# A change to a kernel

A Trainium2 kernel in raw Bass. Each change is traced through the code before it is run; then its result is given, and at the end why.

## The inputs

From the reference program:

~~~python
D_MODEL = 1024
BATCH = 1
SEQ = 1024
DEPTH = 1
GRID_W = 64
CTX_LEN = 256
D_MIX = D_MODEL
F_WIDTH = D_MIX // 4
N_FGROUPS = 4
FGROUP_DIM = F_WIDTH // N_FGROUPS
SSD_WIDTH = D_MIX - F_WIDTH
SSD_HEAD_DIM = 64
SSD_HEADS = SSD_WIDTH // SSD_HEAD_DIM
SSD_GROUPS = 4
HEADS_PER_GROUP = SSD_HEADS // SSD_GROUPS
D_STATE = 128
BC_WIDTH = SSD_GROUPS * D_STATE
CONV_DIM = SSD_WIDTH + 2 * BC_WIDTH
D_CONV = 7
CHUNK = 128
XBC_OFF = F_WIDTH + SSD_WIDTH
IN_WIDTH = XBC_OFF + CONV_DIM + 2 * SSD_HEADS
D_FF = -(-8 * D_MODEL // (3 * 256)) * 256
N_MOD = 6
EPS = 1e-6
DEPTH_2 = 2
N_MIXERS = 2
N_ATTN_LAYERS = (DEPTH_2 + 1) // 2
N_POOL_LAYERS = DEPTH_2 // 2
N_HEADS = 16
QK_NOPE_DIM = 64
QK_ROPE_DIM = 32
V_HEAD_DIM = 64
Q_LORA_RANK = 256
KV_LORA_RANK = 128
ROPE_THETA = 10000.0
Q_BLOCK = 128
POOL_WINDOWS = (2, 4, 8, 16)
N_POOL_GROUPS = 4
POOL_GROUP_DIM = D_MODEL // N_POOL_GROUPS
N_EXPERT_GROUPS = 8
EXPERTS_PER_GROUP = 8
TOP_K_IN_GROUP = 2
D_EXPERT = 256
LN_EPS = 1e-5
def setup_inputs(seed=0):
    out = dict(first_inputs(seed))
    for name, value in second_inputs(seed + 1).items():
        if name != "x":
            out[name + "_2"] = value
    return out
def setup_inputs(seed=0):
    import zlib
    import numpy as np
    out = dict(_drawn_inputs(seed))
    spreads = {}
    factors = {'ctx': 3.363,
     'b_ada': 2.746,
     'conv_b': 6.462,
     'd_skip': 7.714,
     'mla_q_norm_2': 8.0,
     'mla_kv_norm_2': 8.0,
     'pool_b_2': 3.255,
     'moe_b_grp_2': 21.82,
     'moe_b_exp_2': 24.087}
    for name, (base, spread) in spreads.items():
        noise = np.random.default_rng([zlib.crc32(name.encode()), seed]).standard_normal(out[name].shape)
        drawn = base * np.exp(spread * noise) if base else spread * noise
        out[name] = __import__('jax').numpy.asarray(drawn.astype(out[name].dtype))
    for name, factor in factors.items():
        out[name] = (out[name] * factor).astype(out[name].dtype)
    return out
~~~

## The kernel

This version passes the check below. Parts that the changes do not touch are left out, as marked.

~~~python
from contextlib import ExitStack
import numpy as np
import concourse.bass as bass
from concourse import mybir
F32 = mybir.dt.float32
F32R = mybir.dt.float32r
I32 = mybir.dt.int32
U32 = mybir.dt.uint32
BF16 = mybir.dt.bfloat16
ALU = mybir.AluOpType
ACT = mybir.ActivationFunctionType
AX = mybir.AxisListType
ds = bass.ds
P = 128
L = 1024
D = 1024
LC = 256
NT = L // P
NTC = LC // P
# ... lines 20 to 23 left out
HD = 64
NH = 12
NG = 4
HPG = NH // NG
# ... lines 28 to 49 left out
TURNS = (10, 11, 0, 12, 1, 13, 2, 14, 3, 4, 5, 6, 7, 8, 9, 15)
# ... lines 51 to 58 left out
C_ID, C_UP, C_LO, C_SUP, C_NEG, C_IOTA, C_TOK, C_CB, C_SB, C_FREQ = 0, 128, 256, 384, 512, 640, 768, 784, 912, 1040
# ... lines 60 to 67 left out
COL_GSSD, COL_QN, COL_KVN, COL_CB, COL_LN = 32, 38, 40, 41, 41 + NCV
# ... lines 69 to 120 left out
def modulation(nc, K, A):
    NTT = NT + NTC
    with ExitStack() as ctx:
        def sb(n, s, d=F32):
            return ctx.enter_context(nc.sbuf_tensor("ada_" + n, s, d))
# ... lines 126 to 133 left out
        mm, ev, tr, ok = K.sem("ada_mm"), K.sem("ada_ev"), K.sem("ada_tr"), K.sem("ada_ok")
# ... lines 135 to 140 left out
        with nc.Block() as block:
# ... lines 142 to 163 left out
            def _(pe):
# ... lines 165 to 178 left out
                last.then_inc(tr, 1)
# ... lines 180 to 193 left out
            def _(dve):
# ... lines 195 to 205 left out
                dve.wait_ge(tr, 1)
# ... lines 207 to 214 left out
def normed_to_feature_major(nc, K, tag, norm, jobs):
# ... lines 216 to 218 left out
    tr, ev_v, ev_a = K.sem(tag + "_tr"), K.sem(tag + "_ev_v"), K.sem(tag + "_ev_a")
    def bank(g):
        return K.ps[g % NBK]
    with nc.Block() as block:
        @block.scalar
        def _(act):
            for g, (k, t0, t, n, dst, A_, B_) in enumerate(groups):
                if g % 2 == 1:
                    act.wait_ge(tr, g + 1)
                    act.activation(dst[:, k, t * P:(t + n) * P], bank(g)[:, 0:n * P], ACT.Identity,
                                   scale=A_[:, k:k + 1], bias=B_[:, k:k + 1]).then_inc(ev_a, 1)
        @block.vector
        def _(dve):
            for g, (k, t0, t, n, dst, A_, B_) in enumerate(groups):
                if g % 2 == 0:
                    dve.wait_ge(tr, g + 1)
                    dve.tensor_scalar(dst[:, k, t * P:(t + n) * P], bank(g)[:, 0:n * P],
                                      A_[:, k:k + 1], B_[:, k:k + 1], ALU.mult, ALU.add).then_inc(ev_v, 1)
        @block.tensor
        def _(pe):
            for g, (k, t0, t, n, dst, A_, B_) in enumerate(groups):
                if g >= NBK:
                    pe.wait_ge(ev_v if g % 2 == 0 else ev_a, (g - NBK) // 2 + 1)
# ... lines 242 to 244 left out
                last.then_inc(tr, 1)
def projection_weights(K):
    flat = K.XF[:, :, :].rearrange("p a b -> p (a b)")
    K.wz = flat[:, 0:6 * L].rearrange("p (k n) -> p k n", k=KD)
    K.wu = flat[:, 6 * L:8 * L].rearrange("p (k n) -> p k n", k=KD)
    K.late = [flat[:, 10 * L:12 * L], flat[:, 12 * L:14 * L]]
    K.z_in, K.u_in, K.dt_in, K.g_in = (K.sem("pj_" + n) for n in ("z_in", "u_in", "dt_in", "g_in"))
# ... lines 252 to 258 left out
def projections(nc, K, A):
    w_dram = A["w_in"][0].rearrange("(k p) n -> p k n", p=P)
    XF, XFc, HT, HTc, ZT = K.XF, K.XFc, K.HT, K.HTc, K.ZT
    V = XF[:, 10:14, :].rearrange("p a b -> p (a b)").rearrange("p (t n) -> p t n", n=512)
    HH, HHc, HL, HLc = K.HH, K.HHc, K.HL, K.HLc
    ps = K.ps
# ... lines 265 to 267 left out
    with ExitStack() as ctx:
        def sb(n, s, d=F32):
            return ctx.enter_context(nc.sbuf_tensor("pj_" + n, s, d))
# ... lines 271 to 302 left out
        b_in, l_mm, l_ev, l_tr, l_br, l_bv = (K.sem("pj_l" + n) for n in ("bin", "mm", "ev", "tr", "br", "bv"))
        l_in = [K.sem(f"pj_lin{s}") for s in range(2)]
        modT, l_ok, one = sb("modT", [P, 16]), K.sem("pj_lok"), sb("one", [P, P])
        ident = K.cst[:, C_ID:C_ID + P]
        GATES = [(K.G1, 0, 1, 0, 6), (K.G1, 1, 1, 1, 7), (K.G2, 0, 2, 2, 6), (K.G2, 1, 2, 3, 7)]
        with nc.Block() as block:
            @block.sync
            def _(sp):
                def store_gate(n):
                    c, w = Z[n // NT]
                    sp.wait_ge(z_ev, n + 1)
                    sp.dma_start(K.zrow[:, n % NT, c:c + w], gate[n % 2][:, 0:w]).then_inc(z_out[n % 2], 16)
# ... lines 315 to 317 left out
                sp.dma_start(K.dskip[:, :], A["d_skip"].to_broadcast([P, NH])).then_inc(s_in, 16)
# ... lines 319 to 514 left out
            def _(pool):
                pool.memset(dT, 0.0).then_inc(dt_zero, 1)
                pool.memset(one[:, :], 1.0).then_inc(zero, 1)
# ... lines 518 to 523 left out
            def _(dve):
# ... lines 525 to 567 left out
                for n, (G, h, r, j, bank) in enumerate(GATES):
# ... lines 569 to 609 left out
def ssd(nc, K, A):
    XF, XFc, TOK, ps, cst = K.XF, K.XFc, K.TOK, K.ps, K.cst
    Y = XF[:, 0:6, :].rearrange("p a b -> p (a b)").rearrange("p (t n) -> p t n", n=SW)
    K.Y = Y
    ident = cst[:, C_ID:C_ID + P]
    xfc = XFc[:, :, :].rearrange("p a b -> p (a b)")
    NTT = NT + NTC
    fwd = [NT + c for c in range(NTC)] + list(range(NT))
    bwd = [NT + c for c in reversed(range(NTC))] + list(reversed(range(NT)))
    units = [(d, (fwd, bwd)[d][i]) for i in range(NTT) for d in range(2)]
    NU, NUC = len(units), 2 * NTC
    turns = [(NT + c, c) for c in range(NTC)] + [(t, t) for t in range(NTC, NT)] + [(t, t) for t in range(NTC)]
    def slot(t):
        return t - NT if t >= NT else t
    with ExitStack() as ctx:
        def sb(n, s, d=F32):
# ... lines 626 to 642 stand in the diff
            return a[:, t, d * NH:(d + 1) * NH].unsqueeze(2).to_broadcast([P, NH, n])
        def xi(u):
            return u - NUC
        K.v_back, K.z_back = K.sem("sd_vback"), K.sem("sd_zback")
        with nc.Block() as block:
# ... lines 648 to 654 stand in the diff
                    t, sl = turns[n]
                    if n >= 2:
                        pe.wait_ge(ev_a, n - 1)
                        pe.wait_ge(ev_v, n - 1)
                    for f in range(10):
                        last = pe.transpose(ps[3 * (n % 2) + f // 4][:, (f % 4) * P:(f % 4 + 1) * P], feat(t, f), ident)
# ... lines 661 to 679 stand in the diff
                    if u >= 1:
                        pe.wait_ge(st_v, u)
                    for g in range(NG):
                        last = pe.matmul(ps[6 + g // 2][:, (g % 2) * 192:(g % 2) * 192 + 192], TOK[:, slot(t), SW + g * P:SW + (g + 1) * P],
                                         XW[u % 2][:, :, :].rearrange("p h e -> p (h e)")[:, g * 192:(g + 1) * 192], start=True, stop=True)
                    last.then_inc(st_mm, 1)
                    if u < NUC:
                        return
                    pe.wait_ge(st_v, u - 1)
                    if xi(u) >= 1:
                        pe.wait_ge(yo_v, xi(u))
                    for g in range(NG):
                        last = pe.matmul(ps[4 + g // 2][:, (g % 2) * 192:(g % 2) * 192 + 192], feat(t, 10 + g),
                                         Hs[d][:, g * 192:(g + 1) * 192], start=True, stop=True)
                    last.then_inc(yo_mm, 1)
                    pe.wait_ge(m_ok, xi(u) + 1)
                    pe.wait_ge(xd_ok, xi(u) + 1)
# ... lines 697 to 703 stand in the diff
                pe.wait_ge(pre, 5)
                pe.wait_ge(one, 1)
# ... lines 706 to 711 stand in the diff
                    to_tokens(n)
                pe.wait_ge(ev_a, NTT)
                pe.wait_ge(ev_v, NTT)
                for u in range(NUC, NU + 1):
                    if u < NU:
                        stage_a(u)
                    if u > NUC:
                        stage_b(u - 1)
            @block.scalar
            def _(act):
                act.activation(W[:, 0, :], K.alog[:, :], ACT.Exp).then_inc(pre_a, 1)
                act.wait_ge(pre, 2)
                act.activation(ecs[:, :, :], dA[:, :, :], ACT.Exp)
                act.drain()
                act.activation(ecs[:, :, :], ecs[:, :, :], ACT.Ln, bias=1.0).then_inc(pre_a, 1)
                def to_tokens(n):
                    act.wait_ge(tr, n + 1)
                    for b in range(2):
                        last = act.activation(TOK[:, turns[n][1], b * 512:(b + 1) * 512], ps[3 * (n % 2) + b][:, :], ACT.Copy)
                    last.then_inc(ev_a, 1)
                for n in range(NT):
                    to_tokens(n)
                act.wait_ge(ready, 2)
                act.activation(ecs[:, :, :], cs[:, :, :], ACT.Exp)
                act.activation(W[:, :, :], W[:, :, :], ACT.Exp)
                act.activation(Eend[:, :, :], Eend[:, :, :], ACT.Exp).then_inc(pre_a, 1)
# ... lines 738 to 747 stand in the diff
                for d in range(2):
                    last = pool.memset(Hs[d][:, :], 0.0)
                pool.drain()
# ... lines 751 to 768 stand in the diff
                    h3 = Hs[d][:, :].rearrange("p (h e) -> p h e", e=HD)
                    pool.tensor_tensor(h3, h3, per_head(Eend, d, t, HD), ALU.mult).then_inc(dec, 1)
                    if u >= NUC:
                        pool.wait_ge(yo_v, xi(u) + 1)
                        pool.wait_ge(yd_v, xi(u) + 1)
                        pool.tensor_tensor(Y[:, t, :], Y[:, t, :], tmp[:, :], ALU.add).then_inc(y2, 1)
            @block.vector
            def _(dve):
                n24 = [P, NTT, 24]
                dve.tensor_tensor(dt[:, :, :], K.dtr[:, :, :], K.dtb[:, :].unsqueeze(1).to_broadcast(n24), ALU.add).then_inc(pre, 1)
                dve.wait_ge(pre, 1)
                dve.scalar_tensor_tensor(out=dA[:, :, :], in0=dt[:, :, :], scalar=-1.0, in1=dt[:, :, :],
                                         op0=ALU.mult, op1=ALU.min).then_inc(pre, 1)
                dve.wait_ge(pre, 2)
                dve.tensor_single_scalar(dt[:, :, :], dt[:, :, :], 0.0, ALU.max).then_inc(pre, 1)
                dve.wait_ge(pre_a, 2)
                dve.wait_ge(pre, 3)
                dve.tensor_tensor(dt[:, :, :], dt[:, :, :], ecs[:, :, :], ALU.add).then_inc(pre, 1)
                dve.wait_ge(pre, 4)
                dve.scalar_tensor_tensor(out=dA[:, :, :], in0=dt[:, :, :], scalar=-1.0,
                                         in1=W[:, 0, :].unsqueeze(1).to_broadcast(n24), op0=ALU.mult, op1=ALU.mult).then_inc(pre, 1)
                def to_tokens(n):
                    dve.wait_ge(tr, n + 1)
                    dve.tensor_copy(TOK[:, turns[n][1], 1024:1280], ps[3 * (n % 2) + 2][:, 0:256]).then_inc(ev_v, 1)
                for n in range(NT):
                    to_tokens(n)
                dve.wait_ge(csmm, 1)
# ... lines 796 to 817 stand in the diff
                    dve.wait_ge(dec, u + 1)
                    for b in range(2):
                        last = dve.tensor_tensor(Hs[d][:, b * 384:(b + 1) * 384], ps[6 + b][:, 0:384], Hs[d][:, b * 384:(b + 1) * 384], ALU.add)
                    last.then_inc(st_v, 1)
                def stage_b(u):
                    d, t = units[u]
# ... lines 824 to 830 stand in the diff
                        dve.wait_ge(y2, xi(u))
                    for b in range(2):
                        last = dve.tensor_tensor(tmp[:, b * 384:(b + 1) * 384].rearrange("p (h e) -> p h e", e=HD),
                                                 ps[4 + b][:, 0:384].rearrange("p (h e) -> p h e", e=HD),
                                                 ecs[:, t, d * NH + 6 * b:d * NH + 6 * b + 6].unsqueeze(2).to_broadcast([P, 6, HD]), ALU.mult)
                    last.then_inc(yo_v, 1)
                    state(u)
                    dve.wait_ge(yd_mm, xi(u) + 1)
                    for b in range(2):
                        last = dve.tensor_tensor(Y[:, t, b * 384:(b + 1) * 384], ps[2 + b][:, 0:384], Y[:, t, b * 384:(b + 1) * 384], ALU.add)
                    last.then_inc(yd_v, 1)
                for u in range(NUC):
# ... lines 843 to 845 left out
                dve.wait_ge(ev_a, NTT)
                for t in range(NT):
                    last = dve.tensor_tensor(Y[:, t, :].rearrange("p (h e) -> p h e", e=HD), TOK[:, t, 0:SW].rearrange("p (h e) -> p h e", e=HD),
                                             K.dskip[:, :].unsqueeze(2).to_broadcast([P, NH, HD]), ALU.mult)
                last.then_inc(ready, 1)
                for u in range(NUC, NU + 1):
                    if u < NU:
                        stage_a(u)
                    if u > NUC:
                        stage_b(u - 1)
def mixer_output(nc, K, A):
    Y, ZT, V, HT, X, ps = K.Y, K.ZT, K.V, K.HT, K.X, K.ps
# ... lines 858 to 860 left out
    with ExitStack() as ctx:
        def sb(n, s, d=F32):
            return ctx.enter_context(nc.sbuf_tensor("mo_" + n, s, d))
# ... lines 864 to 877 left out
        (wo_in, four, gat, sq, sqd, rt, inv, nrm, tr, eva, evv, f_ev, mm, cpy, sq2, var2, rt2, fin, addd) = (K.sem("mo_" + n) for n in (
            "woin", "four", "gat", "sq", "sqd", "rt", "inv", "nrm", "tr", "eva", "evv", "fev", "mm", "cpy", "sq2", "var2", "rt2", "fin", "addd"))
        dft_dram = A["dft"].rearrange("e (t p) c k -> (e t) p (c k)", p=P)
        K.x_out = [K.sem(f"mo_xout{t}") for t in range(NT)]
        with nc.Block() as block:
# ... lines 883 to 900 left out
            def _(pe):
# ... lines 902 to 910 left out
                for g in range(2 * NJ):
                    j, half = g // 2, g % 2
                    if g >= 4:
                        pe.wait_ge(eva if g % 2 == 0 else evv, (g - 4) // 2 + 1)
# ... lines 915 to 917 left out
                    last.then_inc(tr, 1)
                pe.wait_ge(f_ev, 4)
                pe.wait_ge(eva, NJ)
                pe.wait_ge(evv, NJ)
# ... lines 922 to 945 left out
            def _(act):
# ... lines 947 to 955 left out
                def split(n):
# ... lines 957 to 961 left out
                    if k >= 2:
                        act.wait_ge(eva if q == 0 else evv, k - 1)
# ... lines 964 to 975 left out
                for g in range(0, 2 * NJ, 2):
                    act.wait_ge(tr, g + 1)
                    act.activation(HT[:, 2 + g // 2, 0:512], ps[4 + g % 4][:, :], ACT.Identity,
                                   scale=K.cols[:, COL_GSSD + g // 2:COL_GSSD + g // 2 + 1], bias=0.0).then_inc(eva, 1)
# ... lines 980 to 1001 left out
            def _(dve):
                dve.wait_ge(K.z_back, 16)
                for t in range(NT):
                    dve.tensor_tensor(Y[:, t, :], Y[:, t, :], ZT[:, t, :], ALU.mult).then_inc(gat, 1)
# ... lines 1006 to 1012 left out
                def split(n):
# ... lines 1014 to 1018 left out
                    if q == 1 and k >= 2:
                        dve.wait_ge(evv, k - 1)
                    dve.tensor_tensor(w_lo[n % 4], wo[:, k, :], w_hi[n % 4].bitcast(F32), ALU.subtract)
                    dve.tensor_tensor(m_lo[n % 4], HT[:, k, q * 512:(q + 1) * 512], m_hi[n % 4].bitcast(F32), ALU.subtract).then_inc(s_lo, 1)
                for g in range(1, 2 * NJ, 2):
                    if g in (5, 7):
                        split((g - 5) // 2)
                    dve.wait_ge(tr, g + 1)
                    dve.tensor_scalar(HT[:, 2 + g // 2, 512:1024], ps[4 + g % 4][:, :],
                                      K.cols[:, COL_GSSD + g // 2:COL_GSSD + g // 2 + 1], None, ALU.mult).then_inc(evv, 1)
# ... lines 1029 to 1070 left out
def gate_up(nc, K, A, xreg, xreg_r):
    ps, X = K.ps, K.X
# ... lines 1073 to 1075 left out
    with ExitStack() as ctx:
        def sb(n, s, d=F32):
            return ctx.enter_context(nc.sbuf_tensor("gu_" + n, s, d))
# ... lines 1079 to 1107 left out
        K.gu_silud = silud
# ... lines 1109 to 1128 left out
        with nc.Block() as block:
# ... lines 1130 to 1156 left out
            def _(pe):
                keep_busy(pe, K, 7, 2)
                def turn(g):
# ... lines 1160 to 1165 left out
                    last.then_inc(tr, 1)
# ... lines 1167 to 1198 left out
            def _(act):
                act.wait_ge(var, 1)
                act.activation(rs[:, :], ss[:, :], ACT.Sqrt).then_inc(root, 1)
                def evict(g):
                    k, h = tile_group(g)
                    act.wait_ge(tr, g + 1)
                    act.activation(hi[g // 4][:, k % 4, :], turned_bank(g), ACT.Identity, scale=K.A2[:, k:k + 1],
                                   bias=K.B2[:, k:k + 1]).then_inc(b_hi, 1)
                    if g // 4 != 1:
                        act.activation(full_of(g), turned_bank(g), ACT.Identity, scale=K.A2[:, k:k + 1], bias=K.B2[:, k:k + 1]).then_inc(full, 1)
# ... lines 1209 to 1214 left out
                def split(u, i):
# ... lines 1216 to 1219 left out
                    elif u == 0 and i == 2:
                        act.wait_ge(tr, 16)
# ... lines 1222 to 1398 left out
    K.dn_raw = [xreg[:, 6 * D + s * D:6 * D + (s + 1) * D].rearrange("p (a n) -> p a n", n=512) for s in (2, 3, 0, 1)]
    K.dn_in = [K.sem(f"dn_r{s}") for s in range(NRAW)]
# ... lines 1401 to 1412 left out
    ps, X = K.ps, K.X
# ... lines 1414 to 1417 left out
        def sb(n, s, d=F32):
            return ctx.enter_context(nc.sbuf_tensor("dn_" + n, s, d))
        ops = [sb(f"op{s}", [P, 4, 512], F32R) for s in range(NSLOT)]
        raw = K.dn_raw
        K.dn_extra = extra = sb("extra", [P, NRAW, 512])
# ... lines 1423 to 1601 left out
def first_block(nc, K, A, lasting):
    K.midrow = nc.dram_tensor("midrow", [P, 7, NPAIR, 512], F32).ap()
    with ExitStack() as ctx, ExitStack() as x_ctx, ExitStack() as h_ctx:
        def right(stack, n, s, d=F32, line=32):
            return stack.enter_context(nc.sbuf_tensor(n, s, d, side="right", align_bytes=line))
        K.x_ss = right(ctx, "x_ss", [P, NT])
        K.G1, K.G2 = right(ctx, "G1", [P, D], line=LINE), right(ctx, "G2", [P, D])
# ... lines 1609 to 1611 left out
        K.HH = [h.rearrange("p (k n) -> p k n", k=KD) for h in half]
        K.HHc = high[:, KD * 512:KD * 512 + KD * LC].rearrange("p (k n) -> p k n", k=KD)
        xreg = right(x_ctx, "x1", [P, 10 * D])
        K.XC = xreg[:, :].rearrange("p (t n) -> p t n", n=D)
        K.X = K.XC[:, 0:NT, :]
        K.ZT = xreg[:, 0:NT * SW].rearrange("p (t n) -> p t n", n=SW)
        K.V = xreg[:, NT * SW:NT * SW + NT * 512].rearrange("p (t n) -> p t n", n=512)
        with ExitStack() as under:
            low = right(under, "h1r", [P, 10 * D], F32R)
        K.HL = low[:, 0:KD * L].rearrange("p (k t) -> p k t", t=L)
        K.HLc = low[:, KD * L:KD * L + KD * LC].rearrange("p (k t) -> p k t", t=LC)
        hreg = right(h_ctx, "h1", [P, 10 * D])
        K.HT = hreg[:, 0:KD * L].rearrange("p (k t) -> p k t", t=L)
        K.HTc = hreg[:, KD * L:KD * L + KD * LC].rearrange("p (k t) -> p k t", t=LC)
        K.TOK = hreg[:, :].rearrange("p (t n) -> p t n", n=SW + 512)
        K.hraw = hreg[:, :]
        with ExitStack() as ssd_ctx:
# ... lines 1629 to 1632 left out
            K.XF = ssd_ctx.enter_context(nc.sbuf_tensor("XF", [P, NCV, L], F32, align_bytes=LINE))
# ... lines 1634 to 1649 left out
        K.X = lasting.enter_context(nc.sbuf_tensor("x2", [P, NT, D], F32, align_bytes=LINE))[:, :, :]
# ... lines 1651 to 1657 left out
    K.wq_hi, K.wq_lo = ([[None, None] for s in range(2)] for n in range(2))
    K.wk_hi, K.wk_lo = [None, None], [None, None]
# ... lines 1660 to 1664 left out
        K.wk_hi[s], K.wk_lo[s] = place(2, 64), place(2, 64)
    K.CKV_hi, K.CKV_lo = place(1, L)[:, 0, :], place(1, L)[:, 0, :]
    K.CQ_hi = place(2, L)
# ... lines 1668 to 1690 left out
        last = pool.tensor_tensor(lo, x[:, :, :], hi.bitcast(F32), ALU.subtract)
    return last
def latents(nc, K, A):
    X, HT, ps, cst = K.X, K.HT, K.ps, K.cst
# ... lines 1695 to 1699 left out
        def sb(n, s, d=F32):
            return ctx.enter_context(nc.sbuf_tensor("la_" + n, s, d))
# ... lines 1702 to 1710 left out
        (w_in, p_in, pr, tr0, ev0, mm, ev, sq, var, rt, rc, nm, rope, sins, tr, eva, evv, vmm, ve, one) = (K.sem("la_" + n) for n in (
            "w_in", "p_in", "pr", "tr0", "ev0", "mm", "ev", "sq", "var", "rt", "rc", "nm", "rope", "sins", "tr", "eva", "evv", "vmm", "ve", "one"))
# ... lines 1713 to 1890 left out
    ps, cst = K.ps, K.cst
# ... lines 1892 to 1896 left out
        def sb(n, s, d=F32):
            return ctx.enter_context(nc.sbuf_tensor("at_" + n, s, d))
# ... lines 1899 to 1909 left out
        (m_ok, w_ok, item, q_ev, k_ev, mx, ex, tT, tv, ta, pv, rs_ok, rb_ok, rt, ov, rope) = (K.sem("at_" + n) for n in (
            "mask", "wok", "item", "qev", "kev", "mx", "ex", "tT", "tv", "ta", "pv", "rsok", "rbok", "rt", "ov", "rope"))
# ... lines 1912 to 2127 left out
    OF, X, ps, HT = K.HT, K.X, K.ps, K.VV
# ... lines 2129 to 2131 left out
        def sb(n, s, d=F32):
            return ctx.enter_context(nc.sbuf_tensor("ao_" + n, s, d))
# ... lines 2134 to 2279 left out
        def sb(n, s, d=F32):
            return ctx.enter_context(nc.sbuf_tensor("mla_" + n, s, d))
# ... lines 2282 to 2285 left out
        K.CQ = ctx.enter_context(nc.sbuf_tensor("mla_CQ", [P, 2, L], F32, align_bytes=LINE))
        K.CKV = sb("CKV", [P, L])
        K.KT = [[sb(f"KT{s}{w}", [P, L]) for w in range(2)] for s in range(2)]
        K.CS = [sb(f"CS{w}", [P, L]) for w in range(2)]
        K.VV = sb("VV", [P, NT, D])
        K.wo_in = K.sem("mla_wo_in", lasting=True)
        pairs = ExitStack()
        K.wq = [[pairs.enter_context(nc.sbuf_tensor(f"mla_wq{s}{w}", [P, 2, P], F32, side="right")) for w in range(2)] for s in range(2)]
        K.wk = [pairs.enter_context(nc.sbuf_tensor(f"mla_wk{s}", [P, 2, 64], F32, side="right")) for s in range(2)]
# ... lines 2295 to 2300 left out
        K.WO = sb("WO", [P, KD, D])
# ... lines 2302 to 2304 left out
        K.routing = R = routing_buffers(nc, K, "ro0_", (6, 7, 0), ((0, 4), (4, NT - 1), (NT - 1, NT)))
# ... lines 2306 to 2328 left out
    return (K.known_in[KNOWN.index(n)], 64) if n in KNOWN else (K.g_in[n % AHEAD], landed(n))
# ... lines 2330 to 2349 left out
    def sb(n, s, d=F32):
        return R.ctx.enter_context(nc.sbuf_tensor(tag + n, s, d, side="right"))
# ... lines 2352 to 2366 left out
    cst, NR, n, ts = K.cst, 8 + NE, b - a, slice(a, b)
# ... lines 2368 to 2406 left out
    pool.indirect_dma_start(place, None, K.xrow, bass.IndirectOffsetOnAxis(ap=K.GIDX[:, q:q + 1], axis=0),
                            bounds_check=L - 1, oob_is_err=False).then_inc(sem, 16)
def routing(nc, K, A, layer, tag, R):
    ps, cst = K.ps, K.cst
    xe, r_, Ak, AS = R.xe, R.r_, R.Ak, R.AS
    F, ovc = K.F, K.ovc
    with ExitStack() as ctx:
        def sb(n, s, d=F32):
            return ctx.enter_context(nc.sbuf_tensor(tag + n, s, d))
# ... lines 2416 to 2421 left out
        one, before, code, numbers = (sb(n, [P, P], BF16) for n in ("one", "before", "code", "numbers"))
# ... lines 2423 to 2561 left out
    ps, cst, F = K.ps, K.cst, K.F
    with ExitStack() as ctx:
        def sb(n, s, d=F32):
            return ctx.enter_context(nc.sbuf_tensor(tag + n, s, d))
# ... lines 2566 to 2646 left out
def ranked_experts(nc, K, A, layer, tag, ctx, E):
    ps, cst = K.ps, K.cst
    ident = cst[:, C_ID:C_ID + P]
    hr, place = K.hreg, K.place
    NW, NG, NY = len(TURNS), 4, 3
# ... lines 2652 to 2664 left out
    def sb(n, s, d=F32):
        return ctx.enter_context(nc.sbuf_tensor(tag + n, s, d))
# ... lines 2667 to 2673 left out
    E.turned, E.multiplied, E.before_last, E.scattered = tx, ym, end[NW - 2], [(sc[i], 16 * len(range(i, MAIN, NY))) for i in range(NY)]
    E.x_read, E.windows = gd, NW
# ... lines 2676 to 2865 left out
    ps, cst = K.ps, K.cst
# ... lines 2867 to 2883 left out
        def wait(eng, sem, b, n, least=0):
# ... lines 2885 to 3049 left out
def moe(nc, K, A, layer, R, after):
    with ExitStack() as ctx:
        def sb(n, s, d=F32):
            return ctx.enter_context(nc.sbuf_tensor(f"moe{layer}_" + n, s, d, align_bytes=LINE))
        sb("room", [P, IN_RING, PIECE], F32)
        flat = K.weights[:, :, :].rearrange("p s n -> p (s n)")
        K.place = ring_places(K)
        K.g_in, K.known_in = [K.sem(f"moe{layer}_g{s}") for s in range(AHEAD)], K.known[layer]
        K.last_in = [K.sem(f"moe{layer}_last{k}") for k in range(2)]
        chosen = ExitStack()
        K.F = chosen.enter_context(nc.sbuf_tensor(f"moe{layer}_F", [P, 5, 2 * NT], F32))
        K.ovc = chosen.enter_context(nc.sbuf_tensor(f"moe{layer}_ovc", [NE, 1], F32))
# ... lines 3062 to 3064 left out
        K.WE = [w.rearrange("p (g n) -> p g n", n=PIECE) for w in raw]
        K.W13 = [w[:, 0:KD * 2 * DE].rearrange("p (k j n) -> p k j n", k=KD, j=2) for w in raw]
        K.W2 = [w[:, KD * 2 * DE:].rearrange("p (k n) -> p k n", k=2) for w in raw]
# ... lines 3068 to 3075 left out
        E = Memory()
# ... lines 3077 to 3101 left out
def between_experts(nc, K, A, R, ctx, E):
# ... lines 3103 to 3107 left out
    def sb(n, s, d=F32):
        return ctx.enter_context(nc.sbuf_tensor("be_" + n, s, d))
# ... lines 3110 to 3129 left out
    def sync(sp):
# ... lines 3131 to 3135 left out
        sp.wait_ge(E.x_read, E.windows)
        load_x(0)
        sp.wait_ge(E.multiplied, E.before_last)
# ... lines 3139 to 3142 left out
        sp.wait_ge(E.multiplied, MAIN)
# ... lines 3144 to 3175 left out
    def vector(dve):
# ... lines 3177 to 3185 left out
        def weights():
# ... lines 3187 to 3191 left out
            last.then_inc(ready, 1)
# ... lines 3193 to 3250 left out
    def scalar(act):
        def gate(t):
            act.wait_ge(y_in[t % NX], 16 * (t // NX + 1))
            act.activation(y[t % NX][:, 0, :], y[t % NX][:, 0, :], ACT.Identity, scale=K.GT[:, 0, t:t + 1], bias=0.0).then_inc(gated, 1)
        def first_root(t):
# ... lines 3256 to 3258 left out
            act.activation(d1[:, t:t + 1], q1[:, t:t + 1], ACT.Sqrt, scale=1.0 / D, bias=eps[:, 0:1]).then_inc(root1, 1)
        def first_norm(t):
# ... lines 3261 to 3264 left out
            act.activation(n_[t % NN], X[:, t, :], ACT.Identity, scale=d1[:, t:t + 1], bias=o1[:, t:t + 1]).then_inc(norm1, 1)
# ... lines 3266 to 3272 left out
        def second_root(t):
# ... lines 3274 to 3276 left out
            act.activation(d2[:, t, :], q2[:, t, :], ACT.Sqrt, scale=1.0 / D, bias=eps[:, 0:1]).then_inc(root2, 1)
        def second_norm(t):
            act.wait_ge(scale2, t + 1)
            act.activation(X[:, t, :], X[:, t, :], ACT.Identity, scale=d2[:, t, :], bias=o2[:, t, :]).then_inc(norm2, 1)
# ... lines 3281 to 3307 left out
    def tensor(pe):
# ... lines 3309 to 3323 left out
        def mix(t):
            if t == 0:
                pe.wait_ge(ready, 1)
# ... lines 3327 to 3363 left out
def final_norm(nc, K, A, ctx, E):
    X, ps = K.X, K.ps
    def sb(n, s, d=F32):
        return ctx.enter_context(nc.sbuf_tensor("fn_" + n, s, d))
# ... lines 3368 to 3377 left out
    gb_in, ones, gated, summed, root, scale, normed, out, stored, formed, added, taken = (K.sem("fn_" + n) for n in (
# ... lines 3379 to 3381 left out
    def sync(sp):
# ... lines 3383 to 3385 left out
        sp.wait_ge(E.x_read, E.windows)
        load_x(0)
        sp.wait_ge(E.multiplied, E.before_last)
        sp.dma_start(g, A["ln_g_2"][1, 1:2, :].to_broadcast([P, D])).then_inc(gb_in, 16)
        sp.dma_start(b, A["ln_b_2"][1, 1:2, :].to_broadcast([P, D])).then_inc(gb_in, 16)
        sp.wait_ge(E.multiplied, MAIN)
# ... lines 3392 to 3419 left out
    def vector(dve):
# ... lines 3421 to 3439 left out
        def scales(t):
# ... lines 3441 to 3443 left out
            dve.tensor_tensor(o1[:, t:t + 1], m1[:, t:t + 1], d1[:, t:t + 1], ALU.mult).then_inc(scale, 1)
# ... lines 3445 to 3453 left out
    def scalar(act):
        def gate(t):
# ... lines 3456 to 3460 left out
            act.activation(y[t][:, 0, :], y[t][:, 0, :], ACT.Identity, scale=K.GT[:, 0, t:t + 1], bias=0.0).then_inc(gated, 1)
# ... lines 3462 to 3464 left out
        act.wait_ge(E.turned, 2 * MAIN)
        for t in ON_PE:
            for k in range(2):
                act.activation(gates_on[:, t // 2, k, :], ident, ACT.Identity, scale=K.GT[:, k, t:t + 1], bias=0.0)
        act.activation(factor_on, ident, ACT.Copy, scale=ALPHA).then_inc(formed, 1)
        gate(0)
        for t in range(NT):
# ... lines 3472 to 3474 left out
            act.activation(junk, X[:, t, :], ACT.Square, bias=m1[:, t:t + 1], accum_out=q1[:, t:t + 1])
            act.drain()
            act.activation(d1[:, t:t + 1], q1[:, t:t + 1], ACT.Sqrt, scale=1.0 / D, bias=eps[:, 0:1]).then_inc(root, 1)
            if t == 0:
                gate(1)
            act.wait_ge(scale, t + 1)
            act.activation(X[:, t, :], X[:, t, :], ACT.Identity, scale=d1[:, t:t + 1], bias=o1[:, t:t + 1]).then_inc(normed, 1)
    return Programs(sync, gpsimd, tensor, scalar, vector)
def second_block(nc, K, A, lasting):
    K.yrow = nc.dram_tensor("yrow", [2 * L, D], F32).ap()
# ... lines 3485 to 3489 left out
    with ExitStack() as ctx:
        def sb(n, s, d=F32):
            return ctx.enter_context(nc.sbuf_tensor(n, s, d))
# ... lines 3493 to 3500 left out
        def mixer_and_norms(ctx, E):
            K.routing = routing_buffers(nc, K, "ro1_", (4, 5), ((0, 4), (4, NT)))
            return between_experts(nc, K, A, K.routing, ctx, E)
        def last_norm(ctx, E):
            return final_norm(nc, K, A, ctx, E)
# ... lines 3506 to 3512 left out
    def sem(name, lasting=False):
        s = nc.alloc_semaphore(name=name)
        if not lasting:
            held.append(s)
        return s
# ... lines 3518 to 3522 left out
def build(nc, A):
    with ExitStack() as ctx:
        def sb(n, s, d=F32):
            return ctx.enter_context(nc.sbuf_tensor(n, s, d))
        K = Memory()
        K.sem, K.clear = semaphore_pool(nc)
        K.psum = ctx.enter_context(nc.psum_tensor("psum", [P, 8, 512], F32))
        K.ps = [K.psum[:, i, :] for i in range(8)]
        K.cst = sb("cst", [P, C_W])
# ... lines 3532 to 3537 stand in the diff
_INS = ["x", "c", "ctx", "c_ctx", "w_ada", "b_ada", "g_pre_mix", "g_post_mix", "g_pre_ffn", "g_post_ffn", "w_in", "conv_w",
        "conv_b", "dt_bias", "a_log", "d_skip", "g_ssd", "w_out", "w_gate", "w_up", "w_down", "positions_2", "ln_g_2",
        "ln_b_2", "mla_w_in_2", "mla_q_norm_2", "mla_w_uq_2", "mla_kv_norm_2", "mla_w_ukv_2", "mla_w_o_2",
        "pool_w_2", "pool_b_2", "pool_scale_2", "moe_w_grp_2", "moe_b_grp_2", "moe_w_exp_2", "moe_b_exp_2",
        "moe_w1_2", "moe_w3_2", "moe_w2_2"]
_EXPERTS = ("moe_w1_2", "moe_w3_2", "moe_w2_2")
# ... lines 3544 to 3547 left out
def kernel(**inputs):
# ... lines 3549 to 3554 left out
    for name in [n for n in _INS if n not in _EXPERTS] + list(tables):
        a = np.ascontiguousarray(tables[name] if name in tables else inputs[name])
        arrays[f"in_{name}"] = a
        A[name] = nc.dram_tensor(f"in_{name}", a.shape, mybir.dt.from_np(a.dtype), kind="ExternalInput").ap()
    out = nc.dram_tensor("out_0", (1, L, D), F32, kind="ExternalOutput").ap()
# ... lines 3560 to 3563 left out
~~~

## The check

Each version is built for the chip and then run in the instruction-level simulator with its race detector on. The run must end, and the outputs must be finite and agree with the reference within bounds. A version can fail by a data race, a semaphore race, a deadlock, NaN or inf, wrong values, a read of memory that it has not written, or a refusal by the build. The simulator fills memory that was never written with NaN and refuses most reads of bytes that still belong to an earlier tile.

## Change 1, to the kernel above

~~~diff
--- before.py
+++ after.py
@@ -626,17 +626,20 @@
             return ctx.enter_context(nc.sbuf_tensor("sd_" + n, s, d))
         dt, dA, cs, ecs, W, Eend = (sb(n, [P, NTT, 24]) for n in ("dt", "dA", "cs", "ecs", "W", "Eend"))
         ones = sb("ones", [P, P])
-        E = [sb("E0", [P, NH, P]), xfc[:, 0:NH * P].rearrange("p (h q) -> p h q", q=P)]
+        E = [sb("E0", [P, NH, P])[:, :, :], xfc[:, 0:NH * P].rearrange("p (h q) -> p h q", q=P), sb("E2", [P, NH, P])[:, :, :]]
+        NE_ = len(E)
+        turned_sums = E[2][0:4 * 2 * NH, 0:4, :]
         SCM = [xfc[:, NH * P + 512 * i:NH * P + 512 * i + 512].rearrange("p (g q) -> p g q", q=P) for i in range(2)]
         M = sb("M", [P, NH, P])
         Hs = [sb(f"H{d}", [P, SW]) for d in range(2)]
         tmp = sb("tmp", [P, SW])
         XW = [sb(f"xw{i}", [P, NH, HD]) for i in range(2)]
-        XDT = sb("xdt", [P, NH, HD])
-        (tr, ev_a, ev_v, pre, pre_a, one, csmm, ready, hz, a_mm, a_v, e_ok, m_ok, xw_ok, xd_ok, st_mm, yo_mm, yd_mm,
-         st_v, yo_v, yd_v, dec, y0, y2) = (K.sem("sd_" + n) for n in (
-             "tr", "eva", "evv", "pre", "prea", "one", "csmm", "ready", "hz", "amm", "av", "eok", "mok", "xwok", "xdok",
-             "stmm", "yomm", "ydmm", "stv", "yov", "ydv", "dec", "y0", "y2"))
+        XDT = [sb(f"xdt{i}", [P, NH, HD]) for i in range(2)]
+        (tr, ev_a, ev_v, pre, pre_a, one, csmm, ready, a_mm, a_v, e_ok, m_ok, xw_ok, xd_ok, st_mm, yo_mm, yd_mm,
+         st_v, yo_v, yd_v, dec, y2, cs_ok, cs_out) = (K.sem("sd_" + n) for n in (
+             "tr", "eva", "evv", "pre", "prea", "one", "csmm", "ready", "amm", "av", "eok", "mok", "xwok", "xdok",
+             "stmm", "yomm", "ydmm", "stv", "yov", "ydv", "dec", "y2", "csok", "csout"))
+        e_in = [K.sem(f"sd_ein{i}") for i in range(NE_)]
         def feat(t, f):
             return XF[:, f, t * P:(t + 1) * P] if t < NT else XFc[:, f, (t - NT) * P:(t - NT + 1) * P]
         def per_head(a, d, t, n):
@@ -648,7 +651,20 @@
             @block.sync
             def _(sp):
                 sp.dma_start(K.V, K.vrow).then_inc(K.v_back, 16)
-                sp.dma_start(K.ZT, K.zrow).then_inc(K.z_back, 16)
+                sp.wait_ge(cs_ok, 1)
+                for i in range(2):
+                    sp.dma_start(K.csrow[:, i * 96:(i + 1) * 96, :].rearrange("d r q -> r d q"), turned_sums[:, 2 * i:2 * i + 2, :]).then_inc(cs_out, 16)
+                sp.wait_ge(cs_out, 32)
+                sp.wait_ge(tr, NTC)
+                for u in range(NUC, NU):
+                    d, t = units[u]
+                    x = xi(u)
+                    if x >= NE_:
+                        sp.wait_ge(m_ok, x - NE_ + 1)
+                    sp.dma_start(E[x % NE_].rearrange("p h q -> p (h q)"),
+                                 K.csrow[d, t * 24 + d * NH:t * 24 + (d + 1) * NH, :].rearrange("(o h) q -> o (h q)", o=1).to_broadcast([P, NH * P])).then_inc(e_in[x % NE_], 16)
+                    if x == NE_ - 1:
+                        sp.dma_start(K.ZT, K.zrow).then_inc(K.z_back, 16)
             @block.tensor
             def _(pe):
                 def to_tokens(n):
@@ -661,19 +677,12 @@
                     last.then_inc(tr, 1)
                 def stage_a(u):
                     d, t = units[u]
-                    tri = cst[:, (C_UP, C_LO)[d]:(C_UP, C_LO)[d] + P]
-                    for b in range(4):
-                        n = 4 * xi(u) + b
-                        if n >= 2:
-                            pe.wait_ge(a_v, n - 1)
-                        if b == 0:
-                            for g in range(NG):
-                                last = pe.matmul(ps[n % 2][:, g * P:(g + 1) * P], feat(t, 6 + g), feat(t, 10 + g), start=True, stop=True)
-                        else:
-                            for j in range(4):
-                                h = d * NH + 4 * (b - 1) + j
-                                last = pe.matmul(ps[n % 2][:, j * P:(j + 1) * P], dA[:, t, h:h + 1].to_broadcast([P, P]), tri, start=True, stop=True)
-                        last.then_inc(a_mm, 1)
+                    n = xi(u)
+                    if n >= 2:
+                        pe.wait_ge(a_v, n - 1)
+                    for g in range(NG):
+                        last = pe.matmul(ps[n % 2][:, g * P:(g + 1) * P], feat(t, 6 + g), feat(t, 10 + g), start=True, stop=True)
+                    last.then_inc(a_mm, 1)
                 def stage_b(u):
                     d, t = units[u]
                     pe.wait_ge(xw_ok, u + 1)
@@ -697,7 +706,7 @@
                     if xi(u) >= 1:
                         pe.wait_ge(yd_v, xi(u))
                     for h in range(NH):
-                        last = pe.matmul(ps[2 + h // 6][:, (h % 6) * HD:(h % 6 + 1) * HD], M[:, h, :], XDT[:, h, :], start=True, stop=True)
+                        last = pe.matmul(ps[2 + h // 6][:, (h % 6) * HD:(h % 6 + 1) * HD], M[:, h, :], XDT[u % 2][:, h, :], start=True, stop=True)
                     last.then_inc(yd_mm, 1)
                 for n in range(NT):
                     to_tokens(n)
@@ -706,6 +715,10 @@
                 pe.matmul(ps[6][:, 0:120], cst[:, C_UP:C_UP + P], dA[:, :, 0:NH], start=True, stop=True)
                 pe.matmul(ps[6][:, 120:240], cst[:, C_LO:C_LO + P], dA[:, :, NH:24], start=True, stop=True)
                 pe.matmul(ps[6][:, 240:480], ones[:, :], dA[:, :, :], start=True, stop=True).then_inc(csmm, 1)
+                for i in range(2):
+                    last = pe.matmul(ps[7][0:96, 2 * i * P:(2 * i + 2) * P], dA[:, 4 * i:4 * i + 4, :].rearrange("p t n -> p (t n)"),
+                                     cst[:, C_UP:C_UP + 2 * P], start=True, stop=True)
+                last.then_inc(csmm, 1)
                 for u in range(NUC):
                     stage_b(u)
                 for n in range(NT, NTT):
@@ -738,10 +751,13 @@
                 for n in range(NT, NTT):
                     to_tokens(n)
                 for u in range(NUC, NU):
-                    act.wait_ge(a_v, 4 * xi(u) + 4)
-                    act.activation(E[u % 2][:, :, :], E[u % 2][:, :, :], ACT.Relu, scale=-1.0)
+                    d, t = units[u]
+                    x = xi(u)
+                    act.wait_ge(e_in[x % NE_], 16 * (x // NE_ + 1))
+                    for h in range(NH):
+                        act.activation(E[x % NE_][:, h, :], E[x % NE_][:, h, :], ACT.Relu, scale=-1.0, bias=cs[:, t, d * NH + h:d * NH + h + 1])
                     act.drain()
-                    act.activation(E[u % 2][:, :, :], E[u % 2][:, :, :], ACT.Exp, scale=-1.0).then_inc(e_ok, 1)
+                    act.activation(E[x % NE_], E[x % NE_], ACT.Exp, scale=-1.0).then_inc(e_ok, 1)
             @block.gpsimd
             def _(pool):
                 pool.memset(ones[:, :], 1.0).then_inc(one, 1)
@@ -751,18 +767,25 @@
                 pool.wait_ge(ready, 3)
                 pool.wait_ge(ev_a, NTC)
                 pool.wait_ge(ev_v, NTC)
-                for u, (d, t) in enumerate(units):
+                def weighted(u):
+                    d, t = units[u]
                     if u == NUC:
-                        pool.wait_ge(ready, 4)
                         pool.wait_ge(ev_a, NTT)
                     xs = TOK[:, slot(t), 0:SW].rearrange("p (h e) -> p h e", e=HD)
                     if u >= 2:
                         pool.wait_ge(st_mm, u - 1)
                     pool.tensor_tensor(XW[u % 2][:, :, :], xs, per_head(W, d, t, HD), ALU.mult).then_inc(xw_ok, 1)
                     if u >= NUC:
-                        if xi(u) >= 1:
-                            pool.wait_ge(yd_mm, xi(u))
-                        pool.tensor_tensor(XDT[:, :, :], xs, per_head(dt, d, t, HD), ALU.mult).then_inc(xd_ok, 1)
+                        if xi(u) >= 2:
+                            pool.wait_ge(yd_mm, xi(u) - 1)
+                        pool.tensor_tensor(XDT[u % 2][:, :, :], xs, per_head(dt, d, t, HD), ALU.mult).then_inc(xd_ok, 1)
+                weighted(0)
+                for u, (d, t) in enumerate(units):
+                    if u + 1 < NU:
+                        weighted(u + 1)
+                    if u == NUC:
+                        pool.wait_ge(ready, 4)
+                    if u >= NUC:
                         pool.wait_ge(yo_mm, xi(u) + 1)
                     if u >= 2:
                         pool.wait_ge(st_v, u - 1)
@@ -796,22 +819,18 @@
                 for d in range(2):
                     dve.tensor_copy(cs[:, :, d * NH:(d + 1) * NH], ps[6][:, d * 120:d * 120 + 120].rearrange("p (t h) -> p t h", h=NH))
                 dve.tensor_copy(Eend[:, :, :], ps[6][:, 240:480].rearrange("p (t h) -> p t h", h=24)).then_inc(ready, 1)
+                dve.wait_ge(csmm, 2)
+                dve.tensor_copy(turned_sums[:, :, :], ps[7][0:96, :].rearrange("p (d q) -> p d q", q=P)).then_inc(cs_ok, 1)
                 dve.drain()
                 dve.tensor_tensor(W[:, :, :], Eend[:, :, :], cs[:, :, :], ALU.subtract).then_inc(ready, 1)
                 dve.wait_ge(pre_a, 3)
                 dve.tensor_tensor(W[:, :, :], W[:, :, :], dt[:, :, :], ALU.mult).then_inc(ready, 1)
                 def stage_a(u):
                     d, t = units[u]
-                    for b in range(4):
-                        n = 4 * xi(u) + b
-                        dve.wait_ge(a_mm, n + 1)
-                        if b == 0:
-                            tri = cst[:, (C_UP, C_LO)[d]:(C_UP, C_LO)[d] + P].unsqueeze(1).to_broadcast([P, NG, P])
-                            dve.tensor_tensor(SCM[u % 2], ps[n % 2][:, :].rearrange("p (g q) -> p g q", q=P), tri, ALU.mult).then_inc(a_v, 1)
-                        else:
-                            h = 4 * (b - 1)
-                            dve.tensor_tensor(E[u % 2][:, h:h + 4, :], ps[n % 2][:, :].rearrange("p (g q) -> p g q", q=P),
-                                              cs[:, t, d * NH + h:d * NH + h + 4].unsqueeze(2).to_broadcast([P, 4, P]), ALU.subtract).then_inc(a_v, 1)
+                    n = xi(u)
+                    dve.wait_ge(a_mm, n + 1)
+                    tri = cst[:, (C_UP, C_LO)[d]:(C_UP, C_LO)[d] + P].unsqueeze(1).to_broadcast([P, NG, P])
+                    dve.tensor_tensor(SCM[u % 2], ps[n % 2][:, :].rearrange("p (g q) -> p g q", q=P), tri, ALU.mult).then_inc(a_v, 1)
                 def state(u):
                     d, t = units[u]
                     dve.wait_ge(st_mm, u + 1)
@@ -824,7 +843,7 @@
                     dve.wait_ge(e_ok, xi(u) + 1)
                     if xi(u) >= 1:
                         dve.wait_ge(yd_mm, xi(u))
-                    dve.tensor_tensor(M[:, :, :].rearrange("p (g r) q -> p g r q", r=HPG), E[u % 2][:, :, :].rearrange("p (g r) q -> p g r q", r=HPG),
+                    dve.tensor_tensor(M[:, :, :].rearrange("p (g r) q -> p g r q", r=HPG), E[xi(u) % NE_].rearrange("p (g r) q -> p g r q", r=HPG),
                                       SCM[u % 2].unsqueeze(2).to_broadcast([P, NG, HPG, P]), ALU.mult).then_inc(m_ok, 1)
                     dve.wait_ge(yo_mm, xi(u) + 1)
                     if xi(u) >= 1:
@@ -3532,6 +3551,7 @@
         K.cols = sb("cols", [P, NCOL])
         K.A1, K.B1, K.A2, K.B2 = (sb(n, [P, KD]) for n in ("A1", "B1", "A2", "B2"))
         K.xrow = nc.dram_tensor("xrow", [L, D], F32).ap()
+        K.csrow = nc.dram_tensor("csrow", [2, NT * 2 * NH, P], F32).ap()
         K.zrow, K.vrow = nc.dram_tensor("zrow", [P, NT, SW], F32).ap(), nc.dram_tensor("vrow", [P, NT, 512], F32).ap()
         first_block(nc, K, A, ctx)
         second_block(nc, K, A, ctx)
~~~

### Trace

1. Hunks in order.
   - Buffers: `E` grows to three slots, with `E2` new. `turned_sums` aliases `E[2][0:96, 0:4, :]`. `XDT` becomes two tiles. Semaphores `hz` and `y0` go; `cs_ok`, `cs_out` and `e_in[0..2]` come.
   - sync: `turned_sums` goes out to `K.csrow`, broadcast rows come into `E`, and the `ZT` load is issued later.
   - tensor: `stage_a` keeps only the score matmul, in banks 0 and 1. `XDT[u % 2]` is read. Two matmuls into bank 7 raise `csmm` to 2.
   - scalar: the wait on `a_v` becomes one on `e_in`, and Relu runs per head with a `cs` bias.
   - gpsimd: `weighted(u + 1)` runs one unit ahead, and the wait for `ready` 4 moves.
   - vector: the bank 7 copy is added, and `stage_a` keeps only `SCM`. `M` reads `E[xi(u) % NE_]`.
   - build: the DRAM tensor `csrow`, [2, 192, 128].

2. Is the transposed sum the right one? For i = 0 the stationary operand `dA[:, 0:4, :]` has 96 columns and the moving operand is `C_UP:C_UP + 2P` = 128:384, upper then lower. Bank 7 columns 0:256 become d = 0 and d = 1 for tiles 0..3; i = 1 fills 256:512 for tiles 4..7. The store puts slices 2i and 2i+1 at rows i*96. The load takes rows t*24 + d*12 onward, 12 rows, which agrees. Relu forms relu(cs[p] - cs[q]); the old code formed relu(-(cs[q] - cs[p])). The values match.

3. Is bank 7 free? `to_tokens` uses banks 0 to 5. The second `start=True` clears only bits, and neither matmul accumulates. The copy waits `csmm` 2. The next writer, `stage_b(0)`, waits `xw_ok` 1; `weighted(0)` follows `ready` 3, which follows the copy and `dve.drain()`. That orders it.

4. Can the row loads hit live bytes? `E[1]` lies over context features 0 to 5, last read by transposes n = 0 and 1; `sp.wait_ge(tr, NTC)` covers that. `E[2]` is loaded at x = 2 after `cs_out` 32, so `turned_sums` has left. At x = 3 the queue waits `m_ok` 1, the reader of slot 0. At the last, x = 15, it waits `m_ok` 13, slot 0 again. Each `e_in` has one DMA in flight, because `m_ok` follows `e_ok`, which follows the previous `e_in` wait. The two stores share `cs_out`, but only the total 32 is awaited. The DRAM round trip is thereby ordered, as the Trainium skill's page "DMA: Bandwidth & Descriptors" asks.

5. Does running `weighted` ahead lock up? At u = 3, `weighted(4)` waits `ev_a` 10. The scalar engine needs `tr` 10. The tensor engine reaches those transposes after `stage_b(3)`, which needs `xw_ok` 4 (given at u = 2) and `st_v` 3 (from `dec` 3, given at u = 2). Transposes n = 8 and 9 need `ev_v` 7 and 8, already reached by the first eight. No cycle. At u = 4, `weighted(5)` needs `st_mm` 4, and x = 1 has no `yd_mm` wait. For x = 2, `yd_mm` 1 frees `XDT[0]`. The final trip has no `weighted` to issue. `ready` 4 still precedes the u = 4 `dec`, so it orders the `Y` seed before the first add into `Y`.

6. Which orders left with the removed waits? The scalar engine formerly held `act.wait_ge(a_v, 4 * xi(u) + 4)`. `SCM` raised `a_v` as the first of those four, so `e_ok` told the vector engine that its own `SCM` write had landed. Now the scalar engine waits only `e_in`, fed by sync and DMA. Which line orders `SCM` with `M`?

7. First trips on the vector queue. u = 4: `stage_a(4)` waits `a_mm` 1, writes `SCM[0]`, `a_v` = 1. u = 5: `stage_a(5)` waits `a_mm` 2 and writes `SCM[1]`; then `stage_b(4)` waits `e_ok` 1. The guard `if xi(u) >= 1` is false, so `M` reads `SCM[0]`. The tensor engine's `stage_a(5)` has n = 1 and waits no `a_v`, so `a_mm` 2 says nothing of `SCM[0]`. `e_ok` 1 descends from `cs_ok`, earlier than `SCM[0]`. No drain stands between the two. The write and the read are ordered by issue alone, with one vector instruction between.

8. Does the engine's own order suffice? The Trainium skill's page "VectorE: DVE Perf Modes" says the flush is not a data-visibility fence and that AWS's compiler wants a semaphore for a same-engine read-after-write. It also measured that one intervening vector op removes the stale read, so values may well survive on the chip. A race detector asks for a recorded order, and none is recorded. The kernel's own chains (`dve.wait_ge(pre, 1)`, the kept `dve.drain()`) supply such an order elsewhere.

9. Later trips. For u = 5, `SCM[1]` precedes `M` of u = 4, whose `m_ok` leads to `yd_mm` 1, which `M` of u = 5 awaits. Units 6 to 19 repeat this. Only the first unit is bare.

10. Space, in bytes per partition. Right side: 32 + 8192 + 40960 + 40960 = 90144. `XF` 57344 and `XFc` at least 14336. The `sd_` tiles now: six small 5760, `ones` 512, `E0` and `E2` 12288, `M` 6144, `Hs` 6144, `tmp` 3072, `XW` 6144, `XDT` 6144 = 46208. Sum 208032, against about 212,800 if the 16 KiB scratch holds. `cst` needs at least 4164 if it has one column past 1040; `dtr` 960 and small tiles add at least 600. That may pass the limit by some hundreds of bytes. `C_W`, the placement of `high` and the scratch size are left out, so this stays a risk, not a finding.

11. Operands: `to_broadcast` is on a DMA source, the bias is a [P, 1] slice, and 96 output partitions start at 0. `ZT` at x = 2 still raises `z_back` to 16 for its reader.

12. Weighed: the clearest printed fault is the unordered read of `SCM[0]` by the first `M`, present on every schedule. A refusal for space would come earlier but rests on unseen sizes. The forecast is a data race, with a build refusal next in likelihood.

Verdict before the run: it fails with a data race (chance of passing: 30 in 100).

### Result

The version failed with a data race.

~~~text
RaceCondition: Single-core race (core 0)
READ(XFc) without proper synchronization with prior op WRITE(XFc) which is DVE instruction #304, but this READ is only synchronized with DVE instructions through #295.
Prior Instruction I-3335 : DVE TensorTensor wait:S[sd_amm]>=1 out=[dt.float32@XFc_set+1536:[[2560, 128], [1, 512]]] in=[dt.float32@psum_set:[[4096, 128], [1, 512]], dt.float32@cst_set+128:[[1244, 128], [0, 4], [1, 128]]] op=AluOpType.mult  update:S[sd_av]++1
Current Instruction I-3339 : DVE TensorTensor wait:S[sd_eok]>=1 out=[dt.float32@sd_M_set:[[1536, 128], [1, 1536]]] in=[dt.float32@sd_E0_set:[[1536, 128], [1, 1536]], dt.float32@XFc_set+1536:[[2560, 128], [128, 4], [0, 3], [1, 128]]] op=AluOpType.mult  update:S[sd_mok]++1
~~~

## Trying a fix

Steps 6 and 7 of the trace found this. WRITE #304 is the `SCM[0]` multiply, `S[sd_amm]>=1`, `XFc` offset 1536; the READ is the first `M`, `S[sd_eok]>=1`, synchronized through #295 only. A repair must make `M` wait for its own unit's `a_v`, for which the sole printed place is vector `stage_b`.

~~~diff
--- before.py
+++ after.py
@@ -841,4 +841,5 @@
                 def stage_b(u):
                     d, t = units[u]
+                    dve.wait_ge(a_v, xi(u) + 1)
                     dve.wait_ge(e_ok, xi(u) + 1)
                     if xi(u) >= 1:
~~~

`stage_a(u)` raises `a_v` to `xi(u) + 1`, so the new wait covers the `SCM` write of its unit. That multiply is issued before the wait and needs only the score matmul, so no cycle arises. The next unit's increment follows on the same engine, after the counted one. The build completed, so space held. The `Y` seed still precedes its first add through `ready` 4 and `dec` 5. A second hidden fault in left-out lines is the main risk. Chance of passing: 88 in 100.

The patched version passed the check.

The run confirms that waiting for the unit's own `a_v` cures the fault; the patched version was not run on a chip. "sole printed place is vector `stage_b`" is false: `act.wait_ge(a_v, xi(u) + 1)` before the scalar engine's Relu would carry the order through `e_ok`, but tie Relu to `SCM`. The "must" is too strong as well: a `dve.drain()` between the `SCM` write and `M`, such as the kernel keeps before its `W` subtraction, would also order the pair. Neither of these was run. No run tested a wait in the first unit alone.

## Why change 1 failed

A vector write that a later vector instruction reads needs a recorded order, which issue alone does not give. The rule comes from the message and the Trainium skill's page "VectorE: DVE Perf Modes". Before the change, the scalar engine's `a_v` wait carried that order back through `e_ok`. The page also measured that one intervening vector op removes the stale read, and `stage_a(5)` stands between, so harm on a chip is unclear.

The trace in hindsight. The forecast of the trace was right, and steps 6 and 7 decided it. Step 9's claim that later units are already ordered was not tested: the patched version waits in every unit, and only the first pair was reported. Recounts hold: 16 loads, `m_ok` 13 at x = 15 for slot 0, 46208 bytes of `sd_` tiles.

One figure is false: step 10 gives `XFc` at least 14336 bytes, but the message prints its row as 2560 floats, which is 10240 bytes, so that step's sum is 203936 and not 208032. Step 10's space doubt rested on left-out lines and on that figure. The result settles it, since the build produced a program, and the patched version keeps the same tiles. The round trip through `csrow`, the bank 7 use and the `weighted` order stand in the patched version as well, so they are settled for the simulator.

To carry over. When a change removes a wait on another engine, check whether that engine's later increment was also what ordered one vector instruction's write before a later vector read, and test the first unit, where a guard skips the other wait.
